# A change to a kernel

A Trainium2 kernel in Tile. Each change is traced through the code before it is run; then its result is given, and at the end why.

## The inputs

From the reference program:

~~~python
D_MODEL = 1024
BATCH = 1
SEQ = 1024
DEPTH = 2
N_MIXERS = 2
N_HEADS = 16
HEAD_DIM = D_MODEL // N_HEADS
CONV_WIDTH = 3
BRANCHES = ((128, 1), (512, 4), (2048, 16))
NUM_BUCKETS = 32
MAX_DISTANCE = 2048
D_FF = ((8 * D_MODEL // 3 + 255) // 256) * 256
EPS = 1e-6
NEG_INF = -1e30
kernel_name = "hybrid_shortconv_dilated_attn_swiglu"
_drawn_inputs = setup_inputs
def setup_inputs(seed: int = 0) -> dict:
    key = jax.random.key(seed)
    ks = jax.random.split(key, 14)
    n_conv = (DEPTH + 1) // 2
    n_attn = DEPTH // 2
    f32 = jnp.float32
    nrm = lambda k, shape, scale: jax.random.normal(k, shape, f32) * scale
    return {
        "x": nrm(ks[0], (BATCH, SEQ, D_MODEL), 1.0),
        "mix_norm": 1.0 + nrm(ks[1], (DEPTH, D_MODEL), 0.05),
        "ffn_norm": 1.0 + nrm(ks[2], (DEPTH, D_MODEL), 0.05),
        "final_norm": 1.0 + nrm(ks[3], (D_MODEL,), 0.05),
        "conv_w_in": nrm(ks[4], (n_conv, D_MODEL, 3 * D_MODEL), D_MODEL ** -0.5),
        "conv_kernel": nrm(ks[5], (n_conv, CONV_WIDTH, D_MODEL), CONV_WIDTH ** -0.5),
        "conv_w_out": nrm(ks[6], (n_conv, D_MODEL, D_MODEL), D_MODEL ** -0.5),
        "attn_w_qkv": nrm(ks[7], (n_attn, D_MODEL, 3 * D_MODEL), D_MODEL ** -0.5),
        "attn_w_out": nrm(ks[8], (n_attn, D_MODEL, D_MODEL), D_MODEL ** -0.5),
        "rel_bias": nrm(ks[9], (NUM_BUCKETS, N_HEADS), 0.2),
        "ffn_w_gate": nrm(ks[10], (DEPTH, D_MODEL, D_FF), D_MODEL ** -0.5),
        "ffn_w_up": nrm(ks[11], (DEPTH, D_MODEL, D_FF), D_MODEL ** -0.5),
        "ffn_w_down": nrm(ks[12], (DEPTH, D_FF, D_MODEL), D_FF ** -0.5),
    }
def setup_inputs(seed=0):
    import zlib
    import numpy as np
    out = dict(_drawn_inputs(seed))
    spreads = {}
    factors = {'rel_bias': 3.245}
    for name, (base, spread) in spreads.items():
        noise = np.random.default_rng([zlib.crc32(name.encode()), seed]).standard_normal(out[name].shape)
        drawn = base * np.exp(spread * noise) if base else spread * noise
        out[name] = __import__('jax').numpy.asarray(drawn.astype(out[name].dtype))
    for name, factor in factors.items():
        out[name] = (out[name] * factor).astype(out[name].dtype)
    return out
~~~

## The kernel

This version passes the check below. Parts that the changes do not touch are left out, as marked.

~~~python
import math
from contextlib import ExitStack
import numpy as np
import concourse.bass as bass
import concourse.tile as tile
from concourse import bass_isa, mybir
from concourse._compat import with_exitstack
F32 = mybir.dt.float32
F32R = mybir.dt.float32r
AF = mybir.ActivationFunctionType
ALU = mybir.AluOpType
PSUM = bass.MemoryType.PSUM
DRAM = bass.MemoryType.DRAM
S = 1024
D = 1024
DF = 2816
H = 16
KT = D // 128
FT = DF // 128
HALF = 512
NPAIR = H // 2
EPS = 1e-6
NEG = -1e30
NBUCKET = 32
MAXDIST = 2048
WINOGRAD = (1, 2, 6, 5, 7, 3, 4)
def paired(pairs, chunk, tiles):
    order = [f for c in range(0, pairs, chunk) for a in range(2) for f in range(2 * c + a, 2 * (c + chunk), 2)]
    return order + list(range(2 * pairs, tiles))
FFN_PAIRS, FFN_CHUNK = 9, 3
CONV_PAIRS, CONV_CHUNK = 2, 2
PAGES = 41
SOFT = 4
# ... lines 34 to 41 left out
NG = G3 + 64
def t5_bucket(dist):
    exact = NBUCKET // 2
    df = np.maximum(dist, 1).astype(np.float32)
    large = exact + (np.log(df / np.float32(exact)) / np.float32(math.log(MAXDIST / exact))
                     * np.float32(NBUCKET - exact)).astype(np.int32)
    return np.where(dist < exact, dist, np.minimum(large, NBUCKET - 1))
def bucket_rows():
    oh = np.zeros((NBUCKET + 1, NG), np.float32)
    def put(col, steps, dilation, ok):
        oh[t5_bucket(np.array(steps * dilation))[()] if ok else NBUCKET, col] = 1.0
# ... lines 53 to 63 left out
def view(t, off, dims):
    return bass.AP(tensor=t.tensor, offset=t.offset + off, ap=[t.ap[0]] + [list(d) for d in dims])
@with_exitstack
def trunk(ctx: ExitStack, tc: tile.TileContext, x, gains_in, cwi, ck, cwo, wqkv, wo, relb,
          wg, wu, wd, oneh, ident, out):
    nc = tc.nc
    consts = ctx.enter_context(tc.tile_pool(name="consts", bufs=1))
    pages = ctx.enter_context(tc.tile_pool(name="pages", bufs=1))
    psum = ctx.enter_context(tc.tile_pool(name="psum", bufs=8, space=PSUM))
    dram = ctx.enter_context(tc.tile_pool(name="dram", bufs=1, space=DRAM))
    ctx.enter_context(tc.manual_schedule())
    def page(name, dt=F32):
        return pages.tile([128, 1024], dt, name=name, tag="page", bufs=PAGES)
    scope = {}
    def half_page(name, dt=F32):
        return scope["pool"].tile([128, 512], dt, name=name, tag="half", bufs=scope["halves"])
    def bank():
        return psum.tile([128, 512], F32, name="bank", tag="bank")
    def half(h):
        return slice(h * HALF, (h + 1) * HALF)
    gains = consts.tile([128, 5, KT], F32)
    taps = consts.tile([128, KT, 3], F32)
    ones = consts.tile([128, 128], F32)
    eye = consts.tile([128, 128], F32)
    eps = consts.tile([128, 1], F32)
    scratch = consts.tile([128, 1], F32)
    zcol = consts.tile([128, 2, 1], F32)
    def split(src, dst=None):
        w = src.shape[1]
        if dst is None:
            if w <= HALF:
                t = page("w", F32R)
                dst = t[:, :w], t[:, HALF:HALF + w]
            else:
                dst = page("w_hi", F32R)[:, :w], page("w_lo", F32R)[:, :w]
        hi, lo = dst
        nc.scalar.activation(hi, src, AF.Copy)
        nc.vector.tensor_tensor(out=lo, in0=src, in1=hi, op=ALU.subtract)
        return hi, lo
# ... lines 103 to 105 left out
    def load_raw(upto):
        while raw_state[0] < min(upto + 1, len(raw_src)):
            i = raw_state[0]
            raw_tile[i] = page("raw")
            nc.sync.dma_start(raw_tile[i][:, :raw_src[i].shape[1]], raw_src[i])
            raw_state[0] += 1
    def get_raw(i, ahead=2):
        load_raw(i + ahead)
        return raw_tile[i]
    def ensure(upto):
        while op_state[0] < min(upto + 1, len(ops)):
            made[op_state[0]] = ops[op_state[0]][1]()
            op_state[0] += 1
    def take(key, ahead=1):
        i = op_state[1]
        assert ops[i][0] == key, (ops[i][0], key)
        ensure(i + ahead)
        op_state[1] += 1
        return made.pop(i)
    def add_slab(key, src):
        i = len(raw_src)
        raw_src.append(src)
        ops.append((key, lambda: split(get_raw(i)[:, :src.shape[1]])))
    def add_pair(u, rows, w, eng, upto):
        t = {}
        def combo(a, b, op):
            c = half_page("combo")[:, :w]
            eng.tensor_tensor(out=c, in0=a, in1=b, op=op)
            return c
        def raw(m, n, h):
            load_raw(upto(m))
            return raw_tile[rows[n]][:, h * w:h * w + w]
        def sums():
            t[5] = combo(raw(6, 1, 0), raw(6, 1, 1), ALU.add)
            t[6] = combo(t[5], raw(6, 0, 0), ALU.subtract)
        def summed(m):
            if m not in t:
                if m == 7:
                    t[7] = combo(raw(7, 0, 0), raw(7, 1, 0), ALU.subtract)
                elif m == 3:
                    t[3] = combo(raw(3, 0, 1), t.pop(6), ALU.subtract)
                else:
                    t[5] = combo(raw(6, 1, 0), raw(6, 1, 1), ALU.add)
                    t[6] = combo(t[5], raw(6, 0, 0), ALU.subtract)
            return t[m]
        def part(m):
            return split(summed(m) if m == 6 else (summed(m), t.pop(m))[0])
        combos[u] = summed
        make = {
            1: lambda: split(raw(1, 0, 0)), 2: lambda: split(raw(2, 0, 1)),
            6: lambda: part(6), 5: lambda: part(5), 7: lambda: part(7), 4: lambda: split(raw(4, 1, 1)),
            3: lambda: part(3),
        }
        return {m: (("m", u, m), f) for m, f in make.items()}
    def unit_order(nu):
        order = [(0, 1), (1, 1), (0, 2), (1, 2), (2, 1), (2, 2), (3, 1), (0, 6), (3, 2), (0, 7), (0, 5), (0, 4), (0, 3),
                 (1, 6), (1, 5), (1, 7), (2, 6), (1, 4), (1, 3), (2, 5), (2, 7), (3, 6), (2, 4), (2, 3),
                 (3, 5), (3, 7), (4, 1), (4, 2), (3, 4), (3, 3)]
        for u in range(4, nu - 1):
            order += [(u, 6), (u, 5), (u, 7), (u + 1, 1), (u + 1, 2)]
            if u < nu - 2:
                order += [(u, 4), (u, 3)]
        u = nu - 1
        return order + [(u, 6), (u - 1, 4), (u, 5), (u, 7), (u - 1, 3), (u, 4), (u, 3)]
    def add_units(key, nu, column):
        units, slabs, base = [], {}, len(raw_src)
        for u in range(nu):
            rows = ((0, 1), (2, 5), (3, 6), (4, 7))[u] if u < 4 else (2 * u, 2 * u + 1)
            for n in range(2):
                slabs[rows[n]] = column(u, n)
            ahead = {0: (2, 5), 1: (3, 7), 2: (4, 7), 3: (4, 9)}.get(u, (2 * u + 3, 2 * u + 3))
            units.append(add_pair((key, u), [base + r for r in rows], HALF, nc.vector,
                                  lambda m, a=ahead: base + a[m > 2]))
        raw_src.extend(slabs[r] for r in range(2 * nu))
        ops.extend(units[u][m] for u, m in unit_order(nu))
    def add_down(key, w, pairs, chunk, last):
        for c in range(0, pairs, chunk):
            cols = slice(c * 256, (c + chunk) * 256)
            for n in range(0, KT, 4):
                r = len(raw_src)
                raw_src.extend(w[n + b][:, cols] for b in range(4))
                two = [add_pair((key, c, n + b), (r + b, r + b + 1), chunk * 128, nc.gpsimd,
                                lambda m, r=r: r + (3, 3, 6, 6, 4, 4, 5)[m - 1]) for b in (0, 2)]
                ops.extend(t[m] for m in WINOGRAD for t in two)
        for n in range(KT):
            add_slab(last + (n,), w[n][:, pairs * 256:])
    def add_ffn(i):
        add_units(i, FT, lambda u, n: (wg, wu)[u % 2][i][u - u % 2 + n])
        add_down(i, wd[i], FFN_PAIRS, FFN_CHUNK, ("d", i))
    add_units("ci", 3 * KT // 2, lambda u, n: cwi[(1, 2, 0)[u % 3] * KT + u // 3 * 2 + n])
    add_down("ci", cwo, CONV_PAIRS, CONV_CHUNK, ("co", 1))
    add_ffn(0)
# ... lines 198 to 204 left out
    def product(w, ks, acts, banks):
        whi, wlo = w
        n = len(ks)
        for i, k in enumerate(ks):
            ahi, alo = acts[k]
            a = slice(i * 128, (i + 1) * 128)
            first, last = i == 0, i == n - 1
            for (c0, c1), b in banks.items():
                s = slice(c0, c1)
                b = b[:, :c1 - c0]
                nc.tensor.matmul(b, whi[:, a], ahi[:, s], start=first, stop=False)
                nc.tensor.matmul(b, whi[:, a], alo[:, s], start=False, stop=False)
                nc.tensor.matmul(b, wlo[:, a], ahi[:, s], start=False, stop=last)
            yield
    def run(*gens):
        for _ in zip(*gens):
            pass
        for g in gens:
            for _ in g:
                pass
    HALVES = ((0, HALF), (HALF, S))
    def two_banks():
        return {c: bank() for c in HALVES}
    def both(w, ks, acts):
        banks = two_banks()
        run(product(w, ks, acts, banks))
        return banks
    X = [None] * KT
    class Norm:
        def __init__(self, gi):
            self.g = gi
            self.h = {}
            self.acc = self.rstd = None
        def gain(self, k):
            return gains[:, self.g, k:k + 1]
        def square(self, k, c0=0, c1=S, eng=nc.vector):
            s = slice(c0, c1)
            if self.acc is None:
                self.acc = page("acc")
                self.rstd = page("rstd")
            if k == 0:
                nc.scalar.activation(self.acc[:, s], X[k][:, s], AF.Square)
            else:
                sq = page("sq")
                nc.scalar.activation(sq[:, s], X[k][:, s], AF.Square)
                eng.tensor_tensor(out=self.acc[:, s], in0=self.acc[:, s], in1=sq[:, s], op=ALU.add)
        def add(self, k):
            hi, lo = page("h_hi", F32R), page("h_lo", F32R)
            nc.scalar.activation(hi, X[k], AF.Identity, scale=self.gain(k))
            nc.vector.scalar_tensor_tensor(lo, X[k], self.gain(k), hi, op0=ALU.mult, op1=ALU.subtract)
            self.h[k] = (hi, lo)
            self.square(k)
        def stats(self, c0, c1):
# ... lines 258 to 260 left out
            for t in range(nt):
                nc.tensor.matmul(b[:, t:t + 1], self.acc[:, c0 + 128 * t:c0 + 128 * t + 128], ones[:, 0:1],
                                 start=True, stop=True)
            r = consts.tile([128, KT], F32, name="r", tag="r", bufs=2)
            nc.scalar.activation(r[:, :nt], b[:, :nt], AF.Sqrt, scale=1.0 / D, bias=eps)
            nc.vector.reciprocal(r[:, :nt], r[:, :nt])
            diags = []
            for p0 in range(0, nt, 4):
                n = min(4, nt - p0)
                diag = half_page("diag")
                nc.vector.tensor_tensor(out=view(diag, 0, [[128, n], [1, 128]]),
                                        in0=view(eye, 0, [[0, n], [1, 128]]),
                                        in1=view(r, p0, [[1, n], [0, 128]]), op=ALU.mult)
                diags.append((c0 + 128 * p0, 128 * n, diag))
            yield
            for p0, n, diag in diags:
                b = bank()
                nc.tensor.matmul(b[:, :n], ones, diag[:, :n], start=True, stop=True)
                nc.scalar.activation(self.rstd[:, p0:p0 + n], b[:, :n], AF.Copy)
    def add_to_x(n, banks):
        for (c0, c1), b in banks.items():
            nc.vector.tensor_tensor(out=X[n][:, c0:c1], in0=X[n][:, c0:c1], in1=b[:, :c1 - c0], op=ALU.add)
    tables = dram.tile([H, G3], F32, name="tables")
    def bias_tables():
        rel = consts.tile([NBUCKET + 1, H], F32, name="rel")
        nc.vector.memset(rel, NEG)
        nc.gpsimd.dma_start(rel[:NBUCKET], relb)
        cols = ((0, 512), (512, G0), (G0, G0 + 512), (G0 + 512, NG))
        ohs = [half_page("oh") for c in cols]
        for oh, (c0, c1) in zip(ohs, cols):
            nc.gpsimd.dma_start(oh[:NBUCKET + 1, :c1 - c0], oneh[:, c0:c1])
        yield
        t = [page("t0"), page("t1")]
        for oh, (c0, c1) in zip(ohs, cols):
            w, g = c1 - c0, int(c0 >= G0)
            b = bank()
            nc.tensor.matmul(b[:H, :w], rel, oh[:NBUCKET + 1, :w], start=True, stop=True)
            nc.vector.tensor_copy(t[g][:H, c0 - g * G0:c1 - g * G0], b[:H, :w])
        c0 = N2 - 1 - (3 * A2 + 31 + 63)
        b2, b3 = t[1][:H, c0:c0 + 64], t[1][:H, N2:N2 + 64]
        d, m = half_page("d"), half_page("m")
        d, m = d[:H, :64], m[:H, :64]
        nc.vector.tensor_tensor(out=m, in0=b2, in1=b3, op=ALU.max)
        nc.vector.tensor_tensor(out=d, in0=b2, in1=b3, op=ALU.min)
        nc.vector.tensor_tensor(out=d, in0=d, in1=m, op=ALU.subtract)
        nc.scalar.activation(d, d, AF.Exp)
        nc.scalar.activation(d, d, AF.Ln, bias=1.0)
        nc.vector.tensor_tensor(out=b2, in0=m, in1=d, op=ALU.add)
        nc.gpsimd.dma_start(tables[:, 0:G0], t[0][:H, :G0])
        nc.gpsimd.dma_start(tables[:, G0:G3], t[1][:H, :N2])
    class Strassen:
        def __init__(self, key, norm, nu, pairs, chunk, tiles, source):
            self.key, self.norm, self.nu, self.order = key, norm, nu, unit_order(nu)
            self.pairs, self.chunk, self.tiles, self.source = pairs, chunk, tiles, source
            self.b = {m: [None] * 4 for m in range(1, 8)}
            self.parts = {(q, m): dram.tile([128, HALF], F32, name=f"part_{key}_{q}_{m}")
                          for q in range(pairs) for m in range(1, 8)}
            self.plain = {f: dram.tile([128, S], F32, name=f"plain_{key}_{f}") for f in range(2 * pairs, tiles)}
            self.st, self.quads, self.hid = {}, {}, {}
            self.banks = set()
        def page(self, m, k):
            p = page("b", F32R)
            self.b[m][k] = p[:, :HALF], p[:, HALF:]
            return self.b[m][k]
        def hi(self, m, k, t, eng=nc.vector):
            hi, lo = self.page(m, k)
            nc.scalar.activation(hi, t, AF.Copy)
            return lambda: eng.tensor_tensor(out=lo, in0=t, in1=hi, op=ALU.subtract)
        def mm(self, u, m, b, start=False, ahead=2):
            hi, lo = take(("m", (self.key,) + u, m), ahead)
            n = len(self.b[m])
            for k, (bhi, blo) in enumerate(self.b[m]):
                a = slice(k * 128, k * 128 + 128)
                nc.tensor.matmul(b, hi[:, a], bhi, start=start and k == 0, stop=False, skip_group_check=True)
                nc.tensor.matmul(b, hi[:, a], blo, start=False, stop=False, skip_group_check=True)
                nc.tensor.matmul(b, lo[:, a], bhi, start=False, stop=k == n - 1, skip_group_check=True)
        def save(self, b):
            t = half_page("part")
            nc.scalar.activation(t, b, AF.Copy)
            return t
        def add(self, t, b):
            nc.vector.tensor_tensor(out=t, in0=t, in1=b, op=ALU.add)
            return t
        def bank(self):
            b = bank()
            self.banks.add(b.tensor.name)
            return b
        def fresh(self, v, name):
            return half_page(name) if v.tensor.name in self.banks else v
        def first(self, u):
            d = self.st[u]
            if "q" in d:
                self.add(d["u1"], d.pop("q"))
            return d["u1"]
        def products(self, filled, hooks={}):
            for n, (u, m) in enumerate(self.order):
                d = self.st.setdefault(u, {})
                if m == 1:
                    d["p"] = self.bank()
                    self.mm((u,), 1, d["p"], True)
                    d["u1"] = self.save(d["p"])
                elif m == 2:
                    q = self.bank()
                    self.mm((u,), 2, q, True)
                    d["q"] = q
                elif m == 5:
                    d["r"] = self.bank()
                    self.mm((u,), 5, d["r"], True)
                else:
                    self.mm((u,), m, d["r" if m == 3 else "p"])
                if m in (6, 7):
                    d["u2" if m == 6 else "u3"] = self.save(d["p"])
                if (u, m) == (0, 6):
                    self.first(0)
                if (u, m) in hooks:
                    hooks[u, m]()
                if m == 4:
                    self.out(u, (1, 0), d.pop("p"))
                elif m == 3:
                    self.out(u, (0, 1), self.add(d.pop("u2"), d.pop("r")))
                elif m in (5, 7) and "u3" in d and "r" in d:
                    self.out(u, (1, 1), self.add(d.pop("u3"), d["r"]))
                if m == 2 and u > 3 or (u, m) == (0, 4):
                    for x in (u,) if u else range(4):
                        self.out(x, (0, 0), self.first(x))
                        del self.st[x]["u1"]
                filled(n)
        def store(self, q, c, g):
            if q >= self.pairs:
                nc.gpsimd.dma_start(self.plain[2 * q + c[0]][:, half(c[1])], g)
                return
            self.quads[q, c] = g
            if c != (0, 1):
                nc.gpsimd.dma_start(self.parts[q, {(0, 0): 1, (1, 0): 2, (1, 1): 3}[c]], g)
                return
            b11, b12, b21, b22 = (self.quads.pop((q, d)) for d in ((0, 0), (0, 1), (1, 0), (1, 1)))
            t = {m: half_page("sum") for m in (4, 5, 6, 7)}
            for m, a, b, op in ((5, b12, b11, ALU.subtract), (7, b22, b12, ALU.subtract),
                                (6, t[7], b11, ALU.add), (4, b21, t[6], ALU.subtract)):
                nc.gpsimd.tensor_tensor(out=t[m], in0=a, in1=b, op=op)
            for m in t:
                nc.gpsimd.dma_start(self.parts[q, m], t[m])
        def load_x(self, *ns):
            for n in ns:
                X[n] = page("x")
                nc.sync.dma_start(X[n], self.source[n])
        def feed(self, c):
            tiles = None
            for m in WINOGRAD + (None,):
                new = None
                if m:
                    new = [half_page("hin") for k in range(self.chunk)]
                    for k in range(self.chunk):
                        nc.sync.dma_start(new[k], self.parts[c + k, m])
                if tiles:
                    lows = [self.hi(last, k, t, nc.gpsimd if c == 0 and k == 2 else nc.vector)
                            for k, t in enumerate(tiles)]
                    for lo in lows:
                        lo()
                tiles, last = new, m
                if m:
                    self.b[m] = [None] * self.chunk
                    yield
        def feed_last(self):
            for f in self.plain:
                t = page("hin")
                nc.sync.dma_start(t, self.plain[f])
                self.hid[f] = split(t)
                yield
        def down(self, c, n, feed):
            p, r = {}, {}
            later = {2: (1,), 6: (3,), 5: (4,), 7: (6,), 3: (5,), 4: (7,)}
            def add(n, h, b):
                nc.vector.tensor_tensor(out=X[n][:, half(h)], in0=X[n][:, half(h)], in1=b, op=ALU.add)
            for m in WINOGRAD:
                for k in (n, n + 2):
                    if m == 1:
                        p[k] = bank()
                    if m == 5:
                        r[k] = bank()
                    b = bank() if m == 2 else r[k] if m in (3, 5) else p[k]
                    self.mm((c, k), m, b, m in (1, 2, 5), 4)
                    add(*{1: (k, 0), 2: (k, 0), 6: (k, 1), 5: (k + 1, 1), 7: (k + 1, 1), 3: (k, 1), 4: (k + 1, 0)}[m], b)
                next(feed, None)
                if c == n == 0:
                    self.load_x(*later.get(m, ()))
        def at(self, u, m):
            return self.base + self.order.index((u, m))
        def run(self, start, hooks={}):
            self.base = op_state[1]
            last = self.nu - 1
            def filled(n):
                start(n)
                if self.order[n][0] == last and n >= self.at(last, 2) - self.base:
                    ensure(self.base + n + 2)
                    next(feed, None)
                if self.order[n] == (last, 7):
                    self.load_x(0, 2)
                    ensure(self.at(last, 3) + 6)
            feed = self.feed(0)
            self.products(filled, hooks)
            for c in range(0, self.pairs, self.chunk):
                self.down(c, 0, feed)
                feed = self.feed(c + self.chunk) if c + self.chunk < self.pairs else self.feed_last()
                self.down(c, 4, feed)
            run(feed)
    class Conv(Strassen):
        def __init__(self, norm):
            super().__init__("ci", norm, 3 * KT // 2, CONV_PAIRS, CONV_CHUNK, KT, x)
            self.c, self.g, self.y = {}, {}, {}
        def operand(self, m, k, n, t):
            hi, lo = self.page(m, k)
            nc.scalar.activation(hi, t, AF.Identity, scale=self.norm.gain(n))
            nc.vector.scalar_tensor_tensor(lo, t, self.norm.gain(n), hi, op0=ALU.mult, op1=ALU.subtract)
        def squares(self, ns, h):
            for n in ns:
                self.norm.square(n, h * HALF, h * HALF + HALF, eng=nc.gpsimd)
        def operands(self):
            gain = self.norm.gain
            a, b = half(0), half(1)
            for k in range(4):
                self.operand(1, k, k, X[k][:, a])
            yield
            for k in range(4):
                self.operand(2, k, 4 + k, X[4 + k][:, a])
            yield
            t3, t2 = [], []
            for k in range(4):
                t, u = half_page("t3"), half_page("t2")
                nc.scalar.activation(t, X[k][:, b], AF.Identity, scale=gain(k))
                nc.vector.scalar_tensor_tensor(t, X[4 + k][:, b], gain(4 + k), t, op0=ALU.mult, op1=ALU.subtract)
                nc.vector.scalar_tensor_tensor(u, X[k][:, a], gain(k), t, op0=ALU.mult, op1=ALU.add)
                t3.append(t)
                t2.append(u)
                self.hi(6, k, u)()
                if k == 1:
                    yield
            yield
            for k in range(4):
                self.hi(7, k, t3[k])()
            yield
            for k in range(4):
                nc.gpsimd.tensor_tensor(out=X[k][:, b], in0=X[k][:, b], in1=X[k][:, a], op=ALU.subtract)
            yield
            for k in range(4):
                self.operand(5, k, k, X[k][:, b])
            yield
            for k in range(4):
                nc.vector.scalar_tensor_tensor(t2[k], X[4 + k][:, a], gain(4 + k), t2[k], op0=ALU.mult, op1=ALU.subtract)
                self.hi(4, k, t2[k])()
            yield
            for k in range(4):
                self.operand(3, k, 4 + k, X[4 + k][:, b])
            X[:] = [None] * KT
        def pad(self, t, h):
            p = scope["pool"].tile([128, 64], F32, name="pad", tag="pad", bufs=4)
            cols = lambda t, off, n: view(t, off, [[32, 2], [1, n]])
            nc.gpsimd.tensor_copy(cols(p, 1, 31), cols(self.g[t, h], 448, 31))
            nc.gpsimd.tensor_copy(cols(p, 0, 1), cols(self.g[t, 0], 479, 1) if h else zcol)
            return p
        def conv(self, t, j, h):
            g, p, y = self.g[t, h], self.pad(t, h), half_page("y")
            tap = lambda i: taps[:, j, i:i + 1]
            nc.scalar.activation(y, g, AF.Identity, scale=tap(2))
            for i, w in ((1, 32), (0, 64)):
                for o, a in ((y[:, w:], g[:, :HALF - w]), (y[:, :w], p[:, 64 - w:])):
                    nc.vector.scalar_tensor_tensor(o, a, tap(i), o, op0=ALU.mult, op1=ALU.add)
            nc.vector.tensor_tensor(out=y, in0=y, in1=self.norm.rstd[:, half(h)], op=ALU.mult)
            self.y[t, h] = y
        def out(self, u, c, v):
            q, part = divmod(u, 3)
            t, h = c
            if part == 0:
                self.c[c] = self.fresh(v, "c")
                nc.vector.tensor_tensor(out=self.c[c], in0=v, in1=self.norm.acc[:, half(h)], op=ALU.mult)
            elif part == 1:
                g = self.g[c] = self.c.pop(c)
                nc.vector.tensor_tensor(out=g, in0=g, in1=v, op=ALU.mult)
                if h == 0:
                    self.conv(t, 2 * q + t, 0)
                if (t, 0) in self.g and (t, 1) in self.g:
                    self.conv(t, 2 * q + t, 1)
                    del self.g[t, 0], self.g[t, 1]
            else:
                y = self.y.pop(c)
                nc.vector.tensor_tensor(out=y, in0=y, in1=v, op=ALU.mult)
                self.store(q, c, y)
        def mix(self, group1):
            norm = self.norm
            prep = self.operands()
            stats = norm.stats(0, S)
            def start(n):
                if n == 0:
                    next(prep)
                    ensure(self.at(2, 2))
                elif n == 1:
                    next(prep)
                elif n == 2:
                    ensure(self.at(3, 1))
                    next(prep)
                elif n == 3:
                    ensure(self.at(3, 2))
                elif n == 4:
                    ensure(self.at(0, 7))
                    next(prep)
                    self.squares(range(4), 1)
                elif n == 5:
                    next(prep)
                    self.squares(range(4, KT), 0)
                    self.squares(range(4, KT), 1)
                elif n == 8:
                    next(prep)
                    ensure(self.at(0, 3))
                elif n == 9:
                    next(prep)
                    next(prep, None)
                elif n == 10:
                    ensure(self.at(1, 6))
            def early():
                self.first(1)
                next(stats)
            def late():
                run(stats)
                nc.scalar.activation(norm.acc, norm.rstd, AF.Square)
            self.base = op_state[1]
            ensure(self.at(0, 1))
            next(prep)
            ensure(self.at(0, 2))
            self.squares(range(4), 0)
            self.run(start, {(0, 7): early, (0, 5): late})
            group1("co", self.plain, self.hid)
    class Swiglu(Strassen):
        def __init__(self, i, norm):
            super().__init__(i, norm, FT, FFN_PAIRS, FFN_CHUNK, FT, spill)
            self.f, self.xg, self.xd, self.gate = {}, {}, {}, {}
        def scaled(self, n, h, t, x=None):
            rstd = self.norm.rstd[:, half(h)]
            if x is None:
                nc.vector.scalar_tensor_tensor(t, X[n][:, half(h)], self.norm.gain(n), rstd, op0=ALU.mult, op1=ALU.mult)
            else:
                nc.vector.tensor_tensor(out=t, in0=x, in1=rstd, op=ALU.mult)
            return t
        def first_half(self):
            lo = None
            for k in range(KT):
                t = self.scaled(k, 0, half_page("hcol"))
                self.f[k] = t
                nxt = self.hi(1 + k // 4, k % 4, t)
                if lo:
                    lo()
                lo = nxt
                yield
            lo()
        def gained(self, n):
            t = X[n][:, half(0)]
            nc.scalar.activation(t, X[n][:, half(1)], AF.Identity, scale=self.norm.gain(n))
            self.xg[n] = t
            if n >= 4:
                self.xd[n - 4] = X[n - 4][:, half(1)]
                eng = nc.vector if n == KT - 1 else nc.gpsimd
                eng.tensor_tensor(out=self.xd[n - 4], in0=t, in1=self.xg[n - 4], op=ALU.subtract)
        def second_half(self):
            tt = lambda eng, out, a, b, op: eng.tensor_tensor(out=out, in0=a, in1=b, op=op)
            lo = lambda: None
            rstd = self.norm.rstd[:, half(1)]
            t2s = []
            for k in range(4):
                tt(nc.vector if k < 2 else nc.gpsimd, self.xd[k], self.xd[k], rstd, ALU.mult)
            for k in range(4):
                t2 = X[4 + k][:, half(1)]
                t2s.append(t2)
                tt(nc.vector, t2, self.xd[k], self.f[k], ALU.add)
                nxt = self.hi(6, k, t2)
                lo()
                lo = nxt
                if k == 1:
                    yield
            lo()
            yield
            los = [self.hi(7, k, self.xd[k]) for k in range(4)]
            for f in los:
                f()
            for k in range(4):
                tt(nc.gpsimd, self.xg[k], self.xg[k], rstd, ALU.mult)
            for k in range(4):
                if k >= 2:
                    tt(nc.gpsimd, self.xg[k], self.xg[k], self.f[k], ALU.subtract)
            for k in range(4):
                tt(nc.gpsimd, self.xg[4 + k], self.xg[4 + k], rstd, ALU.mult)
                tt(nc.gpsimd, t2s[k], self.f[4 + k], t2s[k], ALU.subtract)
            yield
            lo = lambda: None
            for k in range(4):
                if k < 2:
                    tt(nc.vector, self.xg[k], self.xg[k], self.f[k], ALU.subtract)
                nxt = self.hi(5, k, self.xg[k])
                lo()
                lo = nxt
            lo()
            yield
            los = [self.hi(4, k, t2s[k]) for k in range(4)]
            for f in los:
                f()
            yield
            los = [self.hi(3, k, self.xg[4 + k], nc.gpsimd) for k in range(4)]
            for f in los:
                f()
            X[:] = [None] * KT
        def out(self, u, c, v):
            if u % 2 == 0:
                g = self.gate[u, c] = self.fresh(v, "gate")
                nc.scalar.activation(g, v, AF.Silu)
                return
            g = self.gate.pop((u - 1, c))
            nc.vector.tensor_tensor(out=g, in0=v, in1=g, op=ALU.mult)
            self.store(u // 2, c, g)
        def feed_forward(self, stats, last_step, after, final=None):
            prep = []
            def start(n):
                if n == 0:
                    next(stats)
                    last_step()
                    ensure(self.at(2, 2))
                elif n == 1:
                    run(stats)
                    prep.append(self.second_half())
                    next(prep[0])
                    ensure(self.at(0, 6))
                    next(prep[0])
                    ensure(self.at(0, 7))
                    next(prep[0])
                elif n == 8:
                    next(prep[0])
                    ensure(self.at(0, 3))
                elif n == 9:
                    next(prep[0])
                    next(prep[0], None)
                elif n == 10:
                    ensure(self.at(1, 6))
            self.run(start)
            key = ("d", self.key)
            if final:
# ... lines 703 to 707 left out
    def by_columns(key, ks, acts, pieces, each, between, wide=4, ahead=1):
        w = {}
        for i, piece in enumerate(pieces):
            for n in range(KT):
                if i == n == 0:
                    w.update({m: take(key + (m,)) for m in range(wide)})
                    ensure(op_state[1] + ahead)
                    banks = {m: {piece: bank()} for m in range(wide)}
                    run(*[product(w[m], ks, acts, banks[m]) for m in banks])
                elif i or n >= wide:
                    if i == 0:
                        w[n] = take(key + (n,), min(ahead, KT - 1 - n) or 1)
                    banks = {n: {piece: bank()}}
                    run(product(w[n], ks, acts, banks[n]))
                add_to_x(n, banks[n])
                each(n, piece)
                between(i, n)
    spill = [dram.tile([128, 1024], F32, name=f"spill{n}") for n in range(KT)]
    def into_ffn(i, norm):
        sw = Swiglu(i, norm)
        pre = []
        def step(k):
            next(pre[0], None)
            sw.gained(k)
        def group1(key, ks, acts):
            def between(j, n):
                nc.scalar.dma_start(spill[n][:, half(j)], X[n][:, half(j)])
                if j == 0:
                    return
                if n == 0:
                    for m in (6, 7):
                        combos[i, 0](m)
                if n == 1:
                    pre.append(norm.stats(0, HALF))
                    next(pre[0])
                elif n == 2:
                    run(pre.pop())
                    pre.append(sw.first_half())
                elif n > 2:
                    for k in ((0, 1), (2, 3), (4, 5), (6,), ())[n - 3]:
                        step(k)
                if n == 2:
                    ensure(op_state[1] + 1)
            by_columns((key, 1), ks, acts, HALVES,
                       lambda n, c: norm.square(n, *c, eng=nc.gpsimd if n < KT - 1 else nc.vector), between)
        def last_step():
            step(KT - 1)
            run(pre[0])
        return sw, group1, norm.stats(HALF, S), last_step
    def load_bias(h):
        t = scope["pool"].tile([128, L1 + L2], F32, name="bias", tag="bias", bufs=2)
        base = tables.offset + h * G3
        for r4 in range(4):
            nc.sync.dma_start(t[32 * r4:32 * r4 + 32, 0:L1],
                              bass.AP(tensor=tables.tensor, offset=base + A1 * r4, ap=[[4 * A1, 4], [1, 8], [1, L1]]))
        nc.sync.dma_start(t[:, L1:L1 + L2], bass.AP(tensor=tables.tensor, offset=base + G0,
                                                    ap=[[A2, 4], [1, 32], [1, L2]]))
        return t
    odram = [dram.tile([128, 1024], F32, name=f"odram{n}") for n in range(NPAIR)]
    def blk(j):
        return (j // 4) * HALF + (j % 4) * 8
    def attention(norm):
        KS, KB, QS, QLO, VT, VB = {}, {}, {}, {}, {}, {}
        vx = scope["pool"].tile([128, 16, 192], F32, name="vx", tag="vx", bufs=1)
        nc.vector.memset(vx[:, :, 64:128], 1.0)
        in_class = lambda t, off=0: view(t, off, [[32, 4], [128, 4], [1, 32]])
        def class_dst(t, h):
            return view(t, h * HALF, [[128, 4], [32, 4], [1, 32]])
        def to_blocks(dst, src):
            for h in range(2):
                nc.scalar.activation(view(dst, h * HALF, [[128, 4], [8, 16], [1, 8]]),
                                     view(src, h * HALF, [[8, 4], [32, 16], [1, 8]]), AF.Copy)
        parts = {}
        def qkv(p, first=False):
            parts[p] = {}
            held = []
            def evacuate(part, h, b):
                rstd = norm.rstd[:, half(h)]
                if part == 2:
                    if h == 0:
                        VT[p] = page("vt")
                    nc.vector.tensor_tensor(out=class_dst(VT[p], h), in0=in_class(b), in1=in_class(rstd), op=ALU.mult)
                    if h == 1:
                        VB[p] = page("vb")
                        to_blocks(VB[p], VT[p])
                    return
                t = parts[p][part, h] = half_page("kq")
                if part == 1:
                    nc.vector.tensor_tensor(out=class_dst(t, 0), in0=in_class(b), in1=in_class(rstd), op=ALU.mult)
                else:
                    nc.vector.scalar_tensor_tensor(t, b, 0.125, rstd, op0=ALU.mult, op1=ALU.mult)
            stats = None
            for part in (1, 0, 2):
                w = take(("qkv", p, part))
                for h in range(2):
                    b = bank()
                    yield from product(w, range(KT), norm.h, {HALVES[h]: b})
                    held.append((part, h, b))
                    if first and (part, h) in ((0, 0), (0, 1)):
                        stats = stats or norm.stats(0, S)
                        next(stats, None)
                    if not first or part == 2 or (part, h) == (0, 1):
                        for e in held:
                            evacuate(*e)
                        held.clear()
                    yield
        def split_kq(p):
# ... lines 815 to 819 left out
            (ka, kb), (qa, qb) = KS[p], QS[p]
            sub = lambda out, a, b: nc.vector.tensor_tensor(out=out, in0=a, in1=b, op=ALU.subtract)
            copy = lambda out, a: nc.scalar.activation(out, a, AF.Copy)
            for h in range(2):
                s, k, q = half(h), t[1, h], t[0, h]
# ... lines 825 to 839 left out
        def transposes(p):
            v, vb = VT.pop(p), VB.pop(p)
            for g in range(4):
                b = bank()
                for i in range(4):
                    u = 4 * g + i
                    src = (vb if u < 8 else v)[:, u % 8 * 128:u % 8 * 128 + 128]
                    nc.tensor.transpose(b[:, i * 128:(i + 1) * 128], src, eye)
                for a in range(2):
                    nc.scalar.activation(vx[:, 4 * g:4 * g + 4, 128 * a:128 * a + 64],
                                         view(b, 64 * a, [[128, 4], [1, 64]]), AF.Copy)
                yield
        def scores(p, a, st):
# ... lines 853 to 855 left out
            bias = st["bias"]
            lf, lh, ld, lp = page("lf"), half_page("lh"), page("ld"), page("lp")
            st.update(lf=lf, lh=lh, ld=ld, lp=lp)
            def mm(o, k, u, qoff, qdims):
                k = k[:, u * 128:u * 128 + 128]
                nc.tensor.matmul(o, k, view(qs, qoff, qdims), start=True, stop=False)
                nc.tensor.matmul(o, k[part], view(q2, qoff, qdims), start=False, stop=True)
            kd = [[128, 4], [1, 32]]
            for c in range(2):
# ... lines 865 to 868 left out
                for ih in range(2):
                    nc.vector.tensor_tensor(out=view(lf, ih * HALF + 64 * c, [[128, 4], [32, 2], [1, 32]]),
                                            in0=view(b, 128 * ih, [[32, 4], [256, 2], [1, 32]]),
                                            in1=view(bias, L1 + L2 - 1 - 32 * ih, [[-A2, 4], [0, 2], [-1, 32]]),
                                            op=ALU.add)
                yield
            b = bank()
            for r4 in range(4):
                mm(b[:, 128 * r4:128 * r4 + 128], ks, 4 + r4, HALF + r4 * 32, kd)
            nc.vector.tensor_tensor(out=view(lh, 0, [[128, 4], [32, 4], [1, 32]]),
                                    in0=view(b, 0, [[32, 4], [128, 4], [1, 32]]),
                                    in1=view(bias, L1 + L2 - 1, [[-A2, 4], [0, 4], [-1, 32]]), op=ALU.add)
            m = page("m")
            st["m"] = m
            nc.vector.tensor_tensor(out=m[:, HALF:], in0=lf[:, HALF:], in1=lh, op=ALU.max)
            yield
            for j in range(0, 8, 2):
# ... lines 886 to 893 left out
                nc.vector.tensor_tensor(out=view(ld, blk(j), [[32, 16], [8, 2], [1, 8]]),
                                        in0=view(b, 0, [[8, 16], [256, 2], [1, 8]]),
                                        in1=view(bias, L1 - 1, [[-A1, 16], [0, 2], [-1, 8]]), op=ALU.add)
                n = 2 if j < 6 else 1
                step = blk(j + 2) - blk(j + 1) if n == 2 else 8
                nc.vector.tensor_tensor(out=view(lp, blk(j + 1), [[32, 16], [step, n], [1, 8]]),
                                        in0=view(b, 128, [[8, 16], [256, n], [1, 8]]),
                                        in1=view(bias, L1 - 1 - 8, [[-A1, 16], [0, n], [-1, 8]]), op=ALU.add)
                if j == 2:
                    nc.vector.tensor_tensor(out=m[:, :HALF], in0=lf[:, :HALF], in1=ld[:, :HALF], op=ALU.max)
                    q = lambda t: view(t, 8, [[32, 16], [1, 24]])
                    nc.vector.tensor_tensor(out=q(m), in0=q(m), in1=q(lp), op=ALU.max)
                yield
# ... lines 907 to 909 left out
            st["mb"] = mb
            nc.gpsimd.partition_all_reduce(mb, m, 128, bass_isa.ReduceOp.max)
            yield
        def softmax(st):
            lf, lh, ld, lp, mb = (st[n] for n in ("lf", "lh", "ld", "lp", "mb"))
            for dst, m in ((lf, mb), (lh, mb[:, HALF:]), (ld, mb),
                           (view(lp, 8, [[32, 16], [1, 24]]), view(mb, 8, [[32, 16], [1, 24]])),
                           (lp[:, HALF:], mb[:, HALF:])):
                nc.vector.tensor_tensor(out=dst, in0=dst, in1=m, op=ALU.subtract)
                nc.scalar.activation(dst, dst, AF.Exp)
                yield
        def values(p, a, st):
# ... lines 922 to 924 left out
            b1 = [[32, 16], [1, 8]]
            def mm(ih, off, dims, u, rhs, first=False, last=False):
                nc.tensor.matmul(view(acc[ih], off, dims), vx[:, u, 64 * a:64 * a + 128], rhs,
                                 start=first, stop=last)
# ... lines 929 to 966 left out
        def slot(n, dense, ndense, late=0):
            def other(k):
                for _ in range(k):
                    next(dense, None)
# ... lines 971 to 978 left out
            if n:
                q, b = divmod(n - 1, 2)
                if b == 0:
                    OZ[q] = tuple(scope["pool"].tile([128, 1024], F32, name=x, tag=x, bufs=1) for x in "oz")
# ... lines 983 to 1016 left out
        def load_attended(ps):
            raw = {p: page("oin") for p in ps}
            for p in ps:
                nc.sync.dma_start(raw[p], odram[p])
            return raw
        def split_attended(raw):
            return {p: split(t) for p, t in raw.items()}
# ... lines 1024 to 1045 left out
        live, bias = {}, {0: load_bias(0)}
# ... lines 1047 to 1087 left out
    with tc.tile_pool(name="first", bufs=1) as scope["pool"]:
# ... lines 1089 to 1092 left out
        norm = Norm(1)
        tab = bias_tables()
        def after(n):
            norm.add(n)
            if n in (0, 2):
                next(tab, None)
        sw.feed_forward(*rest, after)
    with tc.tile_pool(name="second", bufs=1) as scope["pool"]:
        scope["halves"] = 8
        acts = attention(norm)
    with tc.tile_pool(name="third", bufs=1) as scope["pool"]:
# ... lines 1104 to 1106 left out
        norm = Norm(4)
        def final(key, ks, hid):
            pieces = ((0, HALF), (HALF, 768), (768, S))
            def finish(i, ns, rstd, on_pool):
                s = slice(*pieces[i])
                for n in ns:
                    eng = nc.gpsimd if on_pool(n) else nc.vector
                    eng.tensor_tensor(out=X[n][:, s], in0=X[n][:, s], in1=norm.rstd[:, s] if on_pool(n) else rstd,
                                      op=ALU.mult)
                    (nc.sync, nc.scalar)[n % 2].dma_start(out[n][:, s], X[n][:, s])
            stats = []
            def each(n, c):
                i = pieces.index(c)
                if i and n == 1:
                    stats.append(norm.stats(*pieces[i - 1]))
                    next(stats[0])
                norm.square(n, *c, eng=nc.gpsimd if n < KT - 1 else nc.vector)
                s = slice(*c)
                nc.scalar.activation(X[n][:, s], X[n][:, s], AF.Identity, scale=norm.gain(n))
            def between(i, n):
                if (i, n) == (0, 5):
                    nc.scalar.activation(scratch, eps, AF.Sqrt)
                if i and n == 2:
                    run(stats.pop())
                elif i and n > 2:
                    finish(i - 1, ((0, 1), (2, 3), (4, 5), (6,), (7,))[n - 3],
                           norm.rstd[:, slice(*pieces[i - 1])], lambda n: False)
# ... lines 1134 to 1138 left out
    def tiles(w):
        k, n = w.shape
        return w.reshape(k // 128, 128, n // 128, 128).transpose(2, 1, 0, 3).reshape(n // 128, 128, k)
    def rows(w, pairs, chunk):
        k = w.shape[0] // 128
        return tiles(w).reshape(-1, 128, k, 128)[:, :, paired(pairs, chunk, k)].reshape(-1, 128, w.shape[0])
    def cols(v):
        return v.reshape(-1, KT, 128).transpose(2, 0, 1)
# ... lines 1147 to 1160 left out
def kernel(**inputs):
# ... lines 1162 to 1165 left out
    for name, a in layouts({k: np.asarray(v) for k, v in inputs.items()}).items():
        arrays[f"in_{name}"] = np.ascontiguousarray(a)
        aps[name] = nc.dram_tensor(f"in_{name}", a.shape, mybir.dt.from_np(a.dtype), kind="ExternalInput").ap()
    out = nc.dram_tensor("out_0", (KT, 128, S), F32, kind="ExternalOutput").ap()
# ... lines 1170 to 1177 left out
~~~

## The check

Each version is built for the chip and then run in the instruction-level simulator with its race detector on. The run must end, and the outputs must be finite and agree with the reference within bounds. A version can fail by a data race, a semaphore race, a deadlock, NaN or inf, wrong values, a read of memory that it has not written, or a refusal by the build. The simulator fills memory that was never written with NaN and refuses most reads of bytes that still belong to an earlier tile. Tile gives a tile its slot at its first write; tiles of one tag take their slots in the order in which the code first writes them, while other ready work may be reordered; a deadlock over slots is found when the kernel is built.

## Change 1, to the kernel above

~~~diff
--- before.py
+++ after.py
@@ -467,7 +467,7 @@
     class Conv(Strassen):
         def __init__(self, norm):
             super().__init__("ci", norm, 3 * KT // 2, CONV_PAIRS, CONV_CHUNK, KT, x)
-            self.c, self.g, self.y = {}, {}, {}
+            self.c, self.g, self.y, self.waiting = {}, {}, {}, []
         def operand(self, m, k, n, t):
             hi, lo = self.page(m, k)
             nc.scalar.activation(hi, t, AF.Identity, scale=self.norm.gain(n))
@@ -476,7 +476,7 @@
             for n in ns:
                 self.norm.square(n, h * HALF, h * HALF + HALF, eng=nc.gpsimd)
         def operands(self):
-            gain = self.norm.gain
+            gain, stt = self.norm.gain, nc.vector.scalar_tensor_tensor
             a, b = half(0), half(1)
             for k in range(4):
                 self.operand(1, k, k, X[k][:, a])
@@ -484,30 +484,35 @@
             for k in range(4):
                 self.operand(2, k, 4 + k, X[4 + k][:, a])
             yield
-            t3, t2 = [], []
-            for k in range(4):
-                t, u = half_page("t3"), half_page("t2")
-                nc.scalar.activation(t, X[k][:, b], AF.Identity, scale=gain(k))
-                nc.vector.scalar_tensor_tensor(t, X[4 + k][:, b], gain(4 + k), t, op0=ALU.mult, op1=ALU.subtract)
-                nc.vector.scalar_tensor_tensor(u, X[k][:, a], gain(k), t, op0=ALU.mult, op1=ALU.add)
-                t3.append(t)
-                t2.append(u)
-                self.hi(6, k, u)()
-                if k == 1:
-                    yield
-            yield
-            for k in range(4):
-                self.hi(7, k, t3[k])()
-            yield
-            for k in range(4):
-                nc.gpsimd.tensor_tensor(out=X[k][:, b], in0=X[k][:, b], in1=X[k][:, a], op=ALU.subtract)
+            t3, t2 = [half_page("t3") for k in range(4)], [half_page("t2") for k in range(4)]
+            for k in range(4):
+                nc.scalar.activation(t3[k], X[k][:, b], AF.Identity, scale=gain(k))
+            lo = None
+            for k in range(4):
+                stt(t3[k], X[4 + k][:, b], gain(4 + k), t3[k], op0=ALU.mult, op1=ALU.subtract)
+                stt(t2[k], X[k][:, a], gain(k), t3[k], op0=ALU.mult, op1=ALU.add)
+                nxt = self.hi(6, k, t2[k])
+                self.squares((4 + k,), 0)
+                if lo:
+                    lo()
+                lo = nxt
+            lo()
+            yield
+            los = [self.hi(7, k, t3[k]) for k in range(4)]
+            for lo in los:
+                lo()
+            yield
+            for k in range(4):
+                nc.vector.tensor_tensor(out=X[k][:, b], in0=X[k][:, b], in1=X[k][:, a], op=ALU.subtract)
             yield
             for k in range(4):
                 self.operand(5, k, k, X[k][:, b])
             yield
             for k in range(4):
-                nc.vector.scalar_tensor_tensor(t2[k], X[4 + k][:, a], gain(4 + k), t2[k], op0=ALU.mult, op1=ALU.subtract)
-                self.hi(4, k, t2[k])()
+                stt(t2[k], X[4 + k][:, a], gain(4 + k), t2[k], op0=ALU.mult, op1=ALU.subtract)
+            los = [self.hi(4, k, t2[k]) for k in range(4)]
+            for lo in los:
+                lo()
             yield
             for k in range(4):
                 self.operand(3, k, 4 + k, X[4 + k][:, b])
@@ -527,7 +532,10 @@
                     nc.vector.scalar_tensor_tensor(o, a, tap(i), o, op0=ALU.mult, op1=ALU.add)
             nc.vector.tensor_tensor(out=y, in0=y, in1=self.norm.rstd[:, half(h)], op=ALU.mult)
             self.y[t, h] = y
-        def out(self, u, c, v):
+        def out(self, u, c, v, ready=False):
+            if self.waiting is not None and not ready:
+                self.waiting.append((u, c, v))
+                return
             q, part = divmod(u, 3)
             t, h = c
             if part == 0:
@@ -554,19 +562,16 @@
                     next(prep)
                     ensure(self.at(2, 2))
                 elif n == 1:
-                    next(prep)
-                elif n == 2:
                     ensure(self.at(3, 1))
                     next(prep)
                 elif n == 3:
-                    ensure(self.at(3, 2))
+                    ensure(self.at(0, 6))
+                    self.squares(range(4), 1)
                 elif n == 4:
                     ensure(self.at(0, 7))
                     next(prep)
-                    self.squares(range(4), 1)
                 elif n == 5:
                     next(prep)
-                    self.squares(range(4, KT), 0)
                     self.squares(range(4, KT), 1)
                 elif n == 8:
                     next(prep)
@@ -576,18 +581,18 @@
                     next(prep, None)
                 elif n == 10:
                     ensure(self.at(1, 6))
-            def early():
-                self.first(1)
-                next(stats)
-            def late():
+            def spread():
                 run(stats)
                 nc.scalar.activation(norm.acc, norm.rstd, AF.Square)
+                for o in self.waiting:
+                    self.out(*o, ready=True)
+                self.waiting = None
             self.base = op_state[1]
             ensure(self.at(0, 1))
             next(prep)
             ensure(self.at(0, 2))
             self.squares(range(4), 0)
-            self.run(start, {(0, 7): early, (0, 5): late})
+            self.run(start, {(0, 4): lambda: next(stats), (0, 3): spread})
             group1("co", self.plain, self.hid)
     class Swiglu(Strassen):
         def __init__(self, i, norm):
~~~

### Trace

1. Hunks in diff order.
 - `Conv.__init__` gains the list `self.waiting`.
 - `operands` writes four `t3`, then four `t2` (tag "half"). It defers the `lo` writes of operands 6, 7 and 4, drops the yield inside 6, squares `X[4..7]` half 0 there, and moves the subtraction on `X[k][:, b]` from Pool to Vector.
 - `out` queues `(u, c, v)` until `waiting` is None.
 - `start` moves `ensure(self.at(3, 1))` to n=1, ensures (0,6) at n=3, and moves squares of `X[0..3]` half 1 to n=3.
 - Hooks: `early` at (0,7), which ran `self.first(1)` then `next(stats)`, and `late` at (0,5) both go. `next(stats)` alone sits at (0,4), and `spread` at (0,3). Tag "bank" (8 PSUM slots) is touched.

2. Do the generator steps still match their consumers? There are now seven yields: after operands 1, 2, 6, 7, the subtraction, 5 and 4. Calls are: before `run` (1), n=0 (2), n=1 (6), n=4 (7), n=5 (subtraction), n=8 (5), n=9 (4, then 3). The order is (0,1),(1,1),(0,2),(1,2),(2,1),(2,2),(3,1),(0,6),(3,2),(0,7),(0,5),(0,4),(0,3). Thus `b[6]` is filled at n=1 and read at n=7, `b[7]` at n=4 and read at n=9, `b[5]` at n=8 and read at n=10, `b[4]` and `b[3]` at n=9 and read at n=11 and 12. Every operand precedes its product.

3. Are the sums of squares complete and taken from unmodified X? Half 0 of k=0..3 comes before `run`, where k=0 initialises `acc`; half 0 of k=4..7 comes inside operand 6. Half 1 of k=0..3 is at n=3, before the in-place `X[k][:, b]` subtraction at n=5, and half 1 of k=4..7 is at n=5, with those tiles still intact. `acc` half 1 is initialised by k=0 at n=3 before any add. `next(stats)` at n=11 follows all of it, so values hold.

4. New operands: `stt` is Vector with fp32 SBUF operands and a `[128,1]` gain; the moved subtraction is Vector on SBUF. The lambda from `hi` closes over that call's own `hi`, `lo` and `t`, so a list of lambdas does not share a variable. In operand 6, `lo` runs one trip behind and the final `lo()` closes k=3. `t2` is overwritten for operand 4 only after operand 6 has read it, a dependency Tile tracks. Legal.

5. Weight order: `take` asserts the key of `ops[i]`, and `ensure` only advances in that order. At n=3, `ensure(self.at(0, 6))` reaches index 7, against 8 formerly; at n=1 index 6 is reached one step sooner. Page load at n=1: 8 X, `acc`, 8 operand pages, 5 weights, about 5 raws, then 4 operand pages and up to 4 `sq`, about 35 of 41. From n=4 on the ensures are unchanged.

6. Half pages: `scope["halves"]` for the first pool is on an omitted line. Growth can still be judged. The two `diag` pages move from n=9, where four `t2` are still live, to n=11, where operand 4 has consumed them. Deferred `out` calls postpone `c`, `pad` and `y`. No growth beyond the earlier load shows.

7. Order of the deferred outputs: n=10 queues (0,(1,1)) with u3; n=11 queues (0,(1,0)) with the PSUM bank p0, then (0..3,(0,0)). At n=12 `spread` squares rstd into `acc` and replays them: part 0 writes `c[(0,0)]`, u=1 pops it and makes `y[(0,0)]`, u=2 pops that, u=3 writes a new `c[(0,0)]`. `waiting` becomes None before (0,(0,1)) follows. Functionally this matches the dataflow. A consequence: p0 is not released at n=11, since its read by the replay is coded at n=12.

8. PSUM slots, counted by first write:
 - n=0 p0; n=1 p1; n=2 q0; n=3 q1; n=4 p2; n=5 q2; n=6 p3: seven.
 - n=7 (0,6) accumulates in p0, and `self.first(0)` adds q0 and releases it: six.
 - n=8 q3: seven.
 - n=9 (0,7) in p0; no hook any more, so q1 stays pending.
 - n=10 `d["r"] = self.bank()` is r0: eight. Live: p0, p1, q1, p2, q2, p3, q3, r0.
 - n=11 (0,4) accumulates in p0, then the hook calls `next(stats)`, whose `nc.tensor.matmul(b[:, t:t + 1], ...)` first writes a ninth bank.

 The pool has `bufs=8`, and PSUM has eight 2 KiB banks per partition, as the Trainium skill says on its PSUM page, so there is no spare.

9. Which release can serve that ninth bank? p0 is read by the replay at n=12, r0 is written at (0,3), p1..p3 take later products. Only q1, q2 or q3 can go, by `self.add(d["u1"], d.pop("q"))` in `first(x)`. In the new code that is reached only in `for x in (u,) if u else range(4)`, which stands after `hooks[u, m]()` in the same trip. The old `early` ran `self.first(1)` before `next(stats)`: old count at n=9 was seven live after q0 and then six after q1, so stats and r0 both fitted.

10. Does the order of the code bind? The kernel enters `tc.manual_schedule()`. If Vector keeps the code's order, `nc.vector.reciprocal(r...)` and the `diag` multiplies of stats stand ahead of `first(1)`'s add. Reciprocal waits for Sqrt on Scalar, Sqrt for the TensorE matmul into the ninth bank, the matmul for q1's release, and q1's release for the add behind reciprocal: a closed cycle. If ready work is pulled past the blocked stats, the add needs only q1 and u1, both complete, and the cycle opens. Every other printed bank request at full load has its release coded first: `first(0)` at (0,6) before r0, and `first(1)` before stats in the removed block. That fits a schedule that follows the code.

11. Remaining places: `spread` wants two diag banks with p0, r0, p1, p2, p3 live, so five plus one or two: fits once q1..q3 are gone. Accumulation: each `start=True` of the Strassen products has its own bank, and the stats columns accumulate nothing. No race appears, since Tile orders each tile's accesses.

12. Weighing: arithmetic, operand timing and replay order all close. The one fault is the ninth bank asked for at (0,4) before the code that frees q1, q2 and q3. Under a schedule kept in code order the build would meet a slot deadlock there; it escapes only if Vector work is pulled ahead of the blocked statistics. The forecast is a deadlock found at build, with a sizeable remaining chance of a pass.

Verdict before the run: it deadlocks (chance of passing: 36 in 100).

### Result

The version deadlocked.

~~~text
DeadlockException: Deadlock detected!
Tile bank_608 (needed by I-609, InstMatmult from kernel.py::262) is waiting for a slot of tag 'bank' (without tag= or offset=, a tile's tag is its name) of pool 'psum' (bufs=8); all of that tag's slots are held by bank_256, bank_292, bank_367, bank_399, bank_434, bank_463, bank_493, bank_571.
If the tiles on a line above must be live at the same time, raise bufs= for their tag or give some of them another tag.
  line 1175, in kernel: with tile.TileContext(nc) as tc:
~~~

## Trying a fix

Steps 8 to 10 found this fault: bank_608, wanted by I-609, is the statistics bank. The eight holders, bank_256 to bank_571, match step 8's p0, p1, q1, p2, q2, p3, q3, r0. The removed `self.first(1)` at (0,7) must return, ahead of `next(stats)`.

~~~diff
--- before.py
+++ after.py
@@ -593,5 +593,5 @@
             ensure(self.at(0, 2))
             self.squares(range(4), 0)
-            self.run(start, {(0, 4): lambda: next(stats), (0, 3): spread})
+            self.run(start, {(0, 7): lambda: self.first(1), (0, 4): lambda: next(stats), (0, 3): spread})
             group1("co", self.plain, self.hid)
     class Swiglu(Strassen):
~~~

Folding q1 into u1 at (0,7) leaves six banks, r0 makes seven and the statistics eight, so the request fits. The later `self.first(1)` finds no "q" and returns the same u1, so values hold. q2, q3 and the statistics bank free before the diag products need more. The remaining risk is half pages during the deferred replay, since `scope["halves"]` is left out, or a later fault the deadlock hid; both look smaller than the mended one. Chance of passing: 85 in 100.

The patched version passed the check.

The pass confirms that with q1 folded into u1 at (0,7) the statistics bank finds a slot, and that no half-page or later fault stops the check; the patched version was not run on a chip. It cures the fault and gives up only q1's later release. The try's "must return" is too strong: a call of `self.first(1)`, `self.first(2)` or `self.first(3)` in the (0,4) hook before `next(stats)` also frees a bank in time by the count.

## Why change 1 failed

The deciding rule is that a tile waits for a slot of its tag, and that the release it waits for must not itself be ordered behind that request. The first half comes from the message, the second from the closed cycle in the code. Before the change, `early` called `self.first(1)` ahead of `next(stats)`, with r0 not yet open, so the statistics bank had a free slot.

On a chip. The build stops while the instructions are being ordered, so no program exists and nothing reaches a chip.

The trace in hindsight. The forecast was right. Steps 8 and 9 decided it and hold: the count at the `(0, 4)` hook, and the removed protection, `self.first(1)` ahead of `next(stats)`.

The result settles step 10's doubt whether later adds could be pulled past the blocked statistics: they were not. Step 6 had no `scope["halves"]` value to total, and the request for the statistics bank lies in left-out lines; the message confirms it. Step 11's count at `spread` depends on q1, q2 and q3 being freed. The patched version frees q1 at (0,7) and leaves q2 and q3 to the loop after the `(0, 4)` hook, still ahead of `spread`, and it passes.

To carry over. When a change moves a hook that opens a PSUM bank, or removes an early call that frees one, count the banks live at the hook's new place. Where they hold every slot, check that a release the request can wait for is not itself ordered behind the request.
